# A change to a kernel

A Trainium2 kernel in raw Bass. Each change is traced through the code before it is run; then its result is given, and at the end why.

## The inputs

From the reference program:

~~~python
D_MODEL = 2048
BATCH = 1
SEQ = 256
DEPTH = 1
MEM_LEN = 256
GRID_W = 64
N_MIXERS = 4
GROUP_W = D_MODEL // N_MIXERS
ML_HEADS = 4
ML_DH = GROUP_W // ML_HEADS
ML_CHUNK = 64
ML_CONV = 3
HG_HEADS = 4
HG_DK = GROUP_W // HG_HEADS
HG_CHUNK = 16
FN_GROUPS = 4
FN_CH = GROUP_W // FN_GROUPS
NA_HEADS = 8
NA_DH = GROUP_W // NA_HEADS
NA_KH = 8
NA_KW = 16
XA_HEADS = 4
XA_DH = D_MODEL // XA_HEADS
MOE_GROUPS = 4
MOE_PER_GROUP = 8
MOE_EXPERTS = MOE_GROUPS * MOE_PER_GROUP
MOE_TOPK = 2
MOE_FF = D_MODEL // 4
MOE_BLOCK = 128
EPS = 1e-6
F32 = jnp.float32
IN_SIZES = (GROUP_W, GROUP_W, GROUP_W, GROUP_W, 4 * ML_HEADS,
            GROUP_W, GROUP_W, GROUP_W, GROUP_W, GROUP_W,
            GROUP_W,
            GROUP_W, GROUP_W, GROUP_W)
IN_W = 13 * GROUP_W + 4 * ML_HEADS
kernel_name = 'hybrid_parallel_heads_hmoe_encoder'
_drawn_inputs = setup_inputs
def setup_inputs(seed: int = 0) -> dict:
    key = jax.random.key(seed)
    ks = jax.random.split(key, 24)
    nrm = lambda k, shape, scale: jax.random.normal(k, shape, F32) * scale
    gain = lambda k, shape: 1.0 + 0.02 * jax.random.normal(k, shape, F32)
    gate_base = jnp.tile(jnp.concatenate([jnp.zeros((ML_HEADS,), F32), jnp.linspace(3.0, 6.0, ML_HEADS, dtype=F32)]), 2)
    dsc = D_MODEL ** -0.5
    return {
        'x': nrm(ks[0], (BATCH, SEQ, D_MODEL), 1.0),
        'mem': nrm(ks[1], (BATCH, MEM_LEN, D_MODEL), 1.0),
        'norm_mix': gain(ks[2], (DEPTH, D_MODEL)),
        'norm_cross': gain(ks[3], (DEPTH, D_MODEL)),
        'norm_ffn': gain(ks[4], (DEPTH, D_MODEL)),
        'norm_final': gain(ks[5], (D_MODEL,)),
        'norm_mem': gain(ks[6], (D_MODEL,)),
        'w_in': nrm(ks[7], (DEPTH, D_MODEL, IN_W), dsc),
        'mlstm_conv': nrm(ks[8], (DEPTH, ML_CONV, 2 * GROUP_W), ML_CONV ** -0.5),
        'mlstm_gate_bias': gate_base[None, :] + nrm(ks[9], (DEPTH, 4 * ML_HEADS), 0.1),
        'hgrn_lower_bound': nrm(ks[10], (DEPTH, GROUP_W), 0.1),
        'na_rpb': nrm(ks[11], (DEPTH, NA_HEADS, 2 * NA_KH - 1, 2 * NA_KW - 1), 0.05),
        'group_gain': gain(ks[12], (DEPTH, D_MODEL)),
        'w_out': nrm(ks[13], (DEPTH, D_MODEL, D_MODEL), dsc),
        'xa_wq': nrm(ks[14], (DEPTH, D_MODEL, D_MODEL), dsc),
        'xa_wk': nrm(ks[15], (DEPTH, D_MODEL, D_MODEL), dsc),
        'xa_wv': nrm(ks[16], (DEPTH, D_MODEL, D_MODEL), dsc),
        'xa_wo': nrm(ks[17], (DEPTH, D_MODEL, D_MODEL), dsc),
        'moe_router_group': nrm(ks[18], (DEPTH, D_MODEL, MOE_GROUPS), dsc),
        'moe_router_expert': nrm(ks[19], (DEPTH, D_MODEL, MOE_EXPERTS), dsc),
        'moe_w1': nrm(ks[20], (DEPTH, MOE_EXPERTS, D_MODEL, MOE_FF), dsc),
        'moe_w3': nrm(ks[21], (DEPTH, MOE_EXPERTS, D_MODEL, MOE_FF), dsc),
        'moe_w2': nrm(ks[22], (DEPTH, MOE_EXPERTS, MOE_FF, D_MODEL), MOE_FF ** -0.5),
    }
def setup_inputs(seed=0):
    import zlib
    import numpy as np
    out = dict(_drawn_inputs(seed))
    spreads = {}
    factors = {'norm_cross': 8.0, 'norm_final': 7.543, 'norm_mem': 8.0, 'na_rpb': 2.695, 'norm_ffn': 8.0}
    for name, (base, spread) in spreads.items():
        noise = np.random.default_rng([zlib.crc32(name.encode()), seed]).standard_normal(out[name].shape)
        drawn = base * np.exp(spread * noise) if base else spread * noise
        out[name] = jnp.asarray(drawn.astype(out[name].dtype))
    for name, factor in factors.items():
        out[name] = (out[name] * factor).astype(out[name].dtype)
    return out
~~~

## The kernel

This version passes the check below. Parts that the changes do not touch are left out, as marked.

~~~python
from contextlib import ExitStack
import numpy as np
import concourse.bass as bass
from concourse import mybir
ALU = mybir.AluOpType
ACT = mybir.ActivationFunctionType
AX = mybir.AxisListType
F32 = mybir.dt.float32
I32 = mybir.dt.int32
U32 = mybir.dt.uint32
U8 = mybir.dt.uint8
F32R = mybir.dt.float32r
P = 128
D = 2048
KT = D // P
T = 256
NT = T // P
GW = 512
NH = 4
CH = 4
NCH = KT // CH
RING_A = 4
# ... lines 23 to 42 left out
W_IN = [
# ... lines 44 to 49 left out
G_IN = len(W_IN)
G_WK, G_WV, G_WO, G_WQ, G_XO = G_IN, G_IN + 4, G_IN + 8, G_IN + 12, G_IN + 16
HG_LEVELS = 8
HG_LEAD = 3
G_ML = 7
NA_CHUNKS = [(3,), (4, 5), (6, 7), (8, 9), (10, 11), (12, 13), (14,), (15,)]
# ... lines 56 to 82 left out
    before = (c[:, None] < c[None, :]) * 1.0
# ... lines 84 to 101 left out
def flat(v):
    if len(v.shape) == 3:
        return v.rearrange("p a b -> p (a b)")
    return v.rearrange("p a b c -> p (a b c)")
# ... lines 106 to 109 left out
def program(nc, ins, out, dbg=None):
    dbg = dbg or {}
    with ExitStack() as ctx:
# ... lines 113 to 117 left out
        arena = Arena(sb("arena", [P, 202 * 256]))
        def at_r(name, kib, shape):
            return nc.alloc_sbuf_tensor_at(name, shape, F32R, offset=base + int(kib * 1024))
        ident = sb("ident", [P, P])
        cols = sb("cols", [P, 104])
        table = sb("table", [1, 128], I32)
        diag = sb("diag", [P, NT, P])
# ... lines 125 to 128 left out
        ps = ctx.enter_context(nc.psum_tensor("ps", [P, 8, 512], F32))
        h = arena(0, NT, D)
        ring_a = [arena(16 + 8 * i, CH, 512) for i in range(RING_A)]
# ... lines 132 to 145 stand in the diff
        buf["q"], buf["k"] = arena(128, NH, T), arena(132, NH, T)
        buf["mv"] = arena(136, NT, NH, P + 1)
        o = 140.25
        for n in ("mo", "hq", "hff", "hfb", "hi", "hg", "fu", "nq", "nk", "nv"):
# ... lines 150 to 178 left out
        yml = arena(124, NT, GW)
        fa = arena(112, NT, NH, 2, P)
# ... lines 181 to 187 stand in the diff
        qT = arena(80, KT, T)
        xp = [arena(128 + 2 * i, NT, T) for i in range(XA_H)]
# ... lines 190 to 202 left out
        before, ones, iota, iotap = (routec[:, 0:P], routec[:, P:2 * P], routec[:, 2 * P:2 * P + SLOTS],
                                     routec[:, 2 * P + SLOTS:])
# ... lines 205 to 233 left out
        S = {}
# ... lines 235 to 249 left out
        s_ring = [sem(f"ring_a{i}") for i in range(RING_A)]
        s_up = [[sem(f"ring_up{m}_{i}") for i in range(ECH)] for m in range(2)]
        s_dn = [sem(f"ring_dn{i}") for i in range(ECH)]
        block = ctx.enter_context(nc.Block())
# ... lines 254 to 260 stand in the diff
            else:
                base = G_IN + 4 * ((g - G_IN) // 4)
                w, c0 = ins[w_src[base]][0], 512 * (g - base)
            return w[i * CH * P:(i + 1) * CH * P, c0:c0 + 512].rearrange("(c p) n -> p c n", p=P)
# ... lines 265 to 271 left out
        def _(sp):
            for j in range(NT):
                sp.dma_start(x0[:, j, :], ins["x"][0, j * P:(j + 1) * P, :]).then_inc(S["x_half0" if j == 0 else "x_half1"], 16)
            sp.dma_start(ident[:], ins["c_eye"]).then_inc(S["eye_in"], 16)
            for n, name in enumerate(["norm_mix", "norm_cross", "norm_ffn", "norm_mem", "group_gain"]):
                src = ins[name] if name == "norm_mem" else ins[name][0]
                sp.dma_start(rows[n * KT:(n + 1) * KT, :], src.rearrange("(k p) -> k p", p=P)).then_inc(S["rows_in"], 16)
            sp.dma_start(rows[80:104, :], ins["mlstm_conv"][0].rearrange("t (c p) -> (t c) p", p=P)).then_inc(S["rows_in"], 16)
            sp.dma_start(ffn_gain[:], ins["norm_ffn"][0].rearrange("(p k) -> p k", k=KT)).then_inc(S["ffn_in"], 16)
            def load_dense(g):
                for i in range(NCH):
                    c = g * NCH + i
                    if c >= RING_A:
                        sp.wait_ge(S["chunk_used"], c - RING_A + 1)
                    sp.dma_start(ring_a[i], dense_chunk(g, i)).then_inc(s_ring[i], 16)
            for g in range(4):
                load_dense(g)
                if g == 0:
                    with nc.allow_non_contiguous_dma(reason="gate columns"):
                        sp.dma_start(wg, ins["w_in"][0][:, G_COL:G_COL + 16].rearrange("(c p) n -> p c n", p=P)).then_inc(S["wg_in"], 16)
                        sp.dma_start(gbias, ins["mlstm_gate_bias"][0].rearrange("(k h) -> h k", h=NH)).then_inc(S["gbias_in"], 16)
                    sp.dma_start(mem, ins["mem"][0].rearrange("(j p) d -> p j d", p=P)).then_inc(S["mem_in"], 16)
                    sp.dma_start(mixc, ins["c_mix"]).then_inc(S["cmix_in"], 16)
                    sp.dma_start(arena(188.25, 5 * 256), ins["c_dft"]).then_inc(S["cdft_in"], 16)
                    sp.dma_start(hmask_f, ins["c_masks"]).then_inc(S["cmask_in"], 16)
            for g in range(4, G_WO):
                load_dense(g)
            def load_up(e, n, m, i):
                if not (isinstance(n, int) and n == 0):
                    sp.wait_ge(S["up_used0" if m == 0 else "up_used1"], n * ECH + (i + 1 - ECH))
                sp.dma_start(ring_up[m][i], up_chunk(e, m, i)).then_inc(s_up[m][i], 16)
            def load_down(e, n, i):
                if not (isinstance(n, int) and n == 0):
                    sp.wait_ge(S["dn_used"], n * ECH + (i + 1 - ECH))
                sp.dma_start(ring_dn[i], down_chunk(e, i)).then_inc(s_dn[i], 16)
            def load_expert(e, n):
                for m in range(2):
                    for i in range(ECH):
# ... lines 310 to 318 stand in the diff
                sp.dma_start(wr[:, :, 0:NG], ins["moe_router_group"][0].rearrange("(c p) n -> p c n", p=P)).then_inc(S["wr_in"], 16)
                sp.dma_start(wr[:, :, NG:], ins["moe_router_expert"][0].rearrange("(c p) n -> p c n", p=P)).then_inc(S["wr_in"], 16)
            sp.dma_start(routec, ins["c_route"]).then_inc(S["route_in"], 16)
# ... lines 322 to 324 left out
            sp.wait_ge(S["chunk_used"], (G_XO + 4) * NCH)
# ... lines 326 to 329 left out
            sp.wait_ge(S["tab_dve"], 3)
# ... lines 331 to 335 left out
            sp.wait_ge(S["c_tp"], 1)
            sp.dma_start(fgain, ins["norm_final"].rearrange("(a d) -> a d", a=1).to_broadcast([P, D])).then_inc(S["fgain_in"], 16)
            for j in range(NT):
                sp.wait_ge(S["fin_dve"], j + 1)
                sp.dma_start(out[0, j * P:(j + 1) * P, :], res[:, j, :]).then_inc(S["out_done"], 16)
            sp.wait_ge(S["out_done"], 16 * NT)
        @block.gpsimd
        def _(pool):
            nc.gpsimd.memset(gone, 1.0).then_inc(S["pool_step"], 1)
            nc.gpsimd.memset(buf["mv"][:, :, :, P:P + 1], 1.0).then_inc(S["pool_step"], 1)
# ... lines 346 to 352 left out
                nc.gpsimd.tensor_tensor(cut(hqk[s % 2]), cut(he[s % 2]), cut(buf["hff" if w == 0 else "hfb"]),
                                        ALU.mult).then_inc(S["h_mulk"], 1)
# ... lines 355 to 372 left out
        def _(pe):
            mm = nc.tensor.matmul
            def turn(n, src, scales, part=range(KT // 2)):
                for kk in part:
                    q = n * (KT // 2) + kk
                    if q >= 4:
                        pe.wait_ge(S["tp_act" if q % 2 == 0 else "tp_dve"], (q - 4) // 2 + 1)
                    o_ = bank(4 + kk % 4, 2, NT, P)
                    for u in range(2):
                        for j in range(NT):
                            k = 2 * kk + u
                            last = mm(o_[:, u, j, :], src[:, j, k * P:(k + 1) * P], scales[j], start=True, stop=True)
                    last.then_inc(S["tp_pe"], 1)
            def turn_split(n, src, scales, part=range(KT // 2)):
                for kk in part:
                    q = n * (KT // 2) + kk
                    if kk >= 4:
                        pe.wait_ge(S["ts_hi"], q - 3)
                        pe.wait_ge(S["ts_lo"], q - 3)
                    o_ = bank(4 + kk % 4, 2, NT, P)
                    for u in range(2):
                        for j in range(NT):
                            k = 2 * kk + u
                            last = mm(o_[:, u, j, :], src[:, j, k * P:(k + 1) * P], scales[j], start=True, stop=True)
                    last.then_inc(S["ts_pe"], 1)
            def turned_split(n, chunk):
                pe.wait_ge(S["ts_hi"], n * (KT // 2) + CH // 2 * (chunk + 1))
                pe.wait_ge(S["ts_lo"], n * (KT // 2) + CH // 2 * (chunk + 1))
            def group_turned(g0, n, turn_, at):
                pe.wait_ge(S["proj_a"], g0 + n + 1)
                pe.wait_ge(S["proj_b"], g0 + n + 1)
                turn_(at, h, [ident[:]] * 2, part=(2 * n, 2 * n + 1))
            def dense_split(g, feature_major, act, part=range(NCH)):
                b0 = 2 * (g % 2)
                a_hi, a_lo = act
                for i in part:
                    if i == 0 and g >= 2:
                        pe.wait_ge(S["proj_a"], g - 1)
                        pe.wait_ge(S["proj_b"], g - 1)
                    n_split, hi_ring = split_chunk(g, i)
                    for c in range(CH):
                        k, half = i * CH + c, 2 * n_split + c // 2
                        if c % 2 == 0:
                            pe.wait_ge(S["w_lo"], half + 1)
                        hi, lo = hi_ring[half % 4][:, c % 2, :], w_lo[i][:, c, :]
                        if feature_major:
                            for n in range(4):
                                o_ = ps[:, b0 + n // 2, (n % 2) * T:(n % 2 + 1) * T]
                                cut = slice(n * P, (n + 1) * P)
                                mm(o_, hi[:, cut], a_hi[:, k, :], start=(k == 0 and n % 2 == 0), stop=False, skip_group_check=True)
                                mm(o_, hi[:, cut], a_lo[:, k, :], start=False, stop=False, skip_group_check=True)
                                last = mm(o_, lo[:, cut], a_hi[:, k, :], start=False, stop=(k == KT - 1), skip_group_check=True)
                        else:
                            for j in range(NT):
                                o_, rows_ = ps[:, b0 + j, :], slice(j * P, (j + 1) * P)
                                mm(o_, a_hi[:, k, rows_], hi, start=(k == 0), stop=False)
# ... lines 429 to 453 stand in the diff
            for j in range(NT):
# ... lines 455 to 465 left out
            def ml_gates():
# ... lines 467 to 474 left out
                pe.wait_ge(S["silu_act"], 2)
                pe.wait_ge(S["pool_step"], 2)
                pe.wait_ge(S["proj_a"], 3)
                pe.wait_ge(S["proj_b"], 3)
# ... lines 479 to 489 left out
            def ml_values(hd):
                for w in range(2):
                    pe.wait_ge(S["ml_sw"], 2 * hd + w + 1)
                    if hd >= 1:
                        pe.wait_ge(S["ml_y"], hd)
# ... lines 495 to 498 left out
                    for j, tile, u, a, z in parts:
# ... lines 500 to 506 stand in the diff
                    x_hi, x_lo = split[G_IN]
# ... lines 508 to 520 left out
                if G_ML <= g < G_ML + NH:
# ... lines 522 to 530 stand in the diff
                for g in range(NH):
# ... lines 532 to 551 stand in the diff
            pe.wait_ge(S["hp_act"], 8)
            pe.wait_ge(S["silu_act"], 4)
            for hd in range(NH):
                for u in range(NT):
                    last = mm(bank(4 + u, NH, P)[:, hd, :], hqk[1][:, hd, u * P:(u + 1) * P],
                              buf["hq"][:, hd, u * P:(u + 1) * P], start=True, stop=True)
            last.then_inc(S["h_pe"], 1)
# ... lines 559 to 565 stand in the diff
                    pe.wait_ge(S["h_cp"], s)
                qk = hqk[s % 2]
                b0 = 6 - 2 * (s % 2)
# ... lines 569 to 578 left out
            for j in range(NT):
                for hd in range(NH):
                    for u in range(NT):
                        last = mm(bank(4 + j, NH, P)[:, hd, :], decay_to[:, u, hd, j * P:(j + 1) * P],
                                  buf["hi"][:, u, hd * P:(hd + 1) * P], start=(u == 0), stop=(u == NT - 1))
# ... lines 584 to 590 stand in the diff
                    pe.wait_ge(S["h_oev"], 2)
# ... lines 592 to 612 left out
                for u in range(2):
                    for s in range(NT):
                        last = mm(bank(6, 2, NA_D)[:, u, :], npt[:, u, s, :], buf["nv"][:, s, (2 * i + u) * NA_D:(2 * i + u + 1) * NA_D],
                                  start=(s == 0), stop=(s == NT - 1))
# ... lines 617 to 639 stand in the diff
                for j in range(NT):
                    for c in range(NH):
                        last = mm(bank(4 + hd, NT, T)[:, j, :], qT[:, 4 * hd + c, j * P:(j + 1) * P], kT[:, 4 * hd + c, :],
# ... lines 643 to 673 left out
            pe.wait_ge(S["xs_od"], XA_H)
# ... lines 675 to 684 stand in the diff
                    last = mm(bank(4, NT, 36)[:, j, :], xT[:, k_, j * P:(j + 1) * P], wr[:, k_, :], start=(k_ == 0), stop=(k_ == KT - 1))
# ... lines 686 to 704 left out
            mm(ps[0:1, 6, P:2 * P], ost, ident[:], start=True, stop=True).then_inc(S["r_pe"], 1)
# ... lines 706 to 809 left out
        def _(act):
            fn = nc.scalar.activation
            steps, calls = [0], [0]
            def step(ins_):
                steps[0] += 1
                ins_.then_inc(S["act_step"], 1)
                act.wait_ge(S["act_step"], steps[0])
# ... lines 817 to 831 left out
            def turned(n, dst, gain, part=range(KT // 2)):
                for kk in part[::2]:
                    act.wait_ge(S["tp_pe"], n * (KT // 2) + kk + 1)
                    for u in range(2):
                        k = 2 * kk + u
                        last = fn(dst[:, k, :], ps[:, 4 + kk % 4, u * T:(u + 1) * T], ACT.Copy, scale=cols[:, gain * KT + k:gain * KT + k + 1])
                    last.then_inc(S["tp_act"], 1)
            def turned_hi(n, dst, gain, part=range(KT // 2)):
                for kk in part:
                    act.wait_ge(S["ts_pe"], n * (KT // 2) + kk + 1)
                    for u in range(2):
                        k = 2 * kk + u
                        last = fn(dst[:, k, :], ps[:, 4 + kk % 4, u * T:(u + 1) * T], ACT.Copy, scale=cols[:, gain * KT + k:gain * KT + k + 1])
                    last.then_inc(S["ts_hi"], 1)
            def high(g, part):
                for i in part:
                    act.wait_ge(s_ring[i], 16 * (g + 1))
                    if g * NCH + i >= 2:
                        act.wait_ge(S["chunk_used"], g * NCH + i - 1)
                    n, hi_ring = split_chunk(g, i)
                    for u in range(2):
                        fn(hi_ring[(2 * n + u) % 4][:], ring_a[i][:, 2 * u:2 * u + 2, :], ACT.Copy).then_inc(S["w_hi"], 1)
# ... lines 854 to 906 left out
            def ml_normaliser(hd):
                if hd >= 1:
                    act.wait_ge(S["ml_y"], hd)
                for w in range(2):
                    act.wait_ge(S["ml_pv"], 2 * hd + w + 1)
                    fn(st[:, 44 + 2 * w:46 + 2 * w], bank(7 if w == 0 else 5, NT, P + 1)[:, :, P], ACT.Abs).then_inc(S["ml_den"], 1)
            for g in range(G_IN + 1):
# ... lines 914 to 917 left out
                if g == 1:
                    act.wait_ge(S["mem_in"], 16)
                    act.wait_ge(S["ts_lo"], KT // 2)
# ... lines 921 to 924 left out
                if G_ML < g <= G_ML + NH:
# ... lines 926 to 955 stand in the diff
            act.wait_ge(S["h_o"], 1)
            fn(y[:, 0, GW:2 * GW], ps[:, 4, :], ACT.Copy).then_inc(S["h_oev"], 1)
            rsqrt(NT * NH)
            rsqrt(NT)
            for m in range(NA_H // 2 * NT):
                act.wait_ge(S["na_max"], m + 1)
                if m >= 1:
                    act.wait_ge(S["na_t"], m)
# ... lines 964 to 985 stand in the diff
                    if n < 4:
                        high(g0 + n, (0, 1))
                    if n >= 2:
# ... lines 989 to 997 stand in the diff
            def xa_exp(hd):
# ... lines 999 to 1004 left out
            def xa_turned(hd):
                act.wait_ge(S["xs_t"], hd + 1)
                fn(flat(xpt[hd]), ps[:, 4 + hd, :], ACT.Copy).then_inc(S["xs_tev"], 1)
            def xa_out_hi(hd):
                b0 = 2 * (hd % 2)
                act.wait_ge(S["xs_o"], hd + 1)
                fn(split[G_XO][0][:, 4 * hd:4 * hd + 4, :].rearrange("p c t -> p (c t)"), flat(ps[:, b0:b0 + 2, :]), ACT.Copy).then_inc(S["xs_oa"], 1)
# ... lines 1012 to 1025 left out
            xa_turned(2)
            xa_out_hi(1)
# ... lines 1028 to 1037 stand in the diff
            for j in range(NT):
                step(fn(gexp, logit[:, j, 0:NG], ACT.Exp, bias=negm[:, j:j + 1], accum_out=gsum[:, j:j + 1]))
            act.wait_ge(S["r_dve"], 2)
            fn(vdif, vdif, ACT.Exp).then_inc(S["r_act"], 1)
            act.wait_ge(S["ffn_in"], 16)
            for k in range(0, KT, 2):
                act.wait_ge(S["g_pe"], k + 1)
                fn(xsT[:, k, 0:SLOTS], ps[:, 4 + k % 4, :], ACT.Copy, scale=ffn_gain[:, k:k + 1]).then_inc(S["g_act"], 1)
            act.wait_ge(S["sg_pe"], 1)
            fn(flat(selgT), flat(ps[:, 4:6, :]), ACT.Copy).then_inc(S["sg_act"], 1)
# ... lines 1048 to 1051 left out
            def up_out(n, m):
# ... lines 1053 to 1055 left out
                fn(up_ev[:, m, :], ps[:, m, :], ACT.Copy).then_inc(S["ev_g" if m == 0 else "ev_u"], 1)
            def silu(n):
# ... lines 1058 to 1060 left out
                fn(flat(sg), flat(bank(2, ECH, EB)), ACT.Silu).then_inc(S["e_sg"], 1)
# ... lines 1062 to 1111 left out
        def _(dve):
            V = nc.vector
            steps, calls, norms = [0], [0], [0]
            def step(ins_):
                steps[0] += 1
                ins_.then_inc(S["dve_step"], 1)
                dve.wait_ge(S["dve_step"], steps[0])
# ... lines 1119 to 1136 left out
            def turned(n, dst, gain, part=range(KT // 2)):
                for kk in part[1::2]:
                    dve.wait_ge(S["tp_pe"], n * (KT // 2) + kk + 1)
                    for u in range(2):
                        k = 2 * kk + u
                        last = V.tensor_scalar(dst[:, k, :], ps[:, 4 + kk % 4, u * T:(u + 1) * T],
                                               cols[:, gain * KT + k:gain * KT + k + 1], None, ALU.mult)
                    last.then_inc(S["tp_dve"], 1)
            def turned_lo(n, dst, hi, gain, part=range(KT // 2)):
                for kk in part:
                    dve.wait_ge(S["ts_hi"], n * (KT // 2) + kk + 1)
                    for u in range(2):
                        k = 2 * kk + u
                        last = V.scalar_tensor_tensor(dst[:, k, :], ps[:, 4 + kk % 4, u * T:(u + 1) * T],
                                                      cols[:, gain * KT + k:gain * KT + k + 1], hi[:, k, :].bitcast(F32),
                                                      ALU.mult, ALU.subtract)
                    last.then_inc(S["ts_lo"], 1)
            def low(g, part):
                for i in part:
                    n, hi_ring = split_chunk(g, i)
                    for u in range(2):
                        dve.wait_ge(S["w_hi"], 2 * n + u + 1)
                        V.tensor_tensor(w_lo[i][:, 2 * u:2 * u + 2, :], ring_a[i][:, 2 * u:2 * u + 2, :],
                                        hi_ring[(2 * n + u) % 4][:].bitcast(F32), ALU.subtract).then_inc(S["w_lo"], 1)
            def dense_out(g, dst, scale=1.0):
                dve.wait_ge(S["chunk_used"], NCH * (g + 1))
                src = ps[:, 2 * (g % 2) + 1, :] if len(dst.shape) == 2 else bank(2 * (g % 2) + 1, NH, P)
                (V.tensor_copy(dst, src) if scale == 1.0 else V.tensor_scalar(dst, src, scale, None, ALU.mult)).then_inc(S["proj_b"], 1)
            def dense_add(g, n):
                dve.wait_ge(S["chunk_used"], NCH * (g + 1))
                for j in range(NT):
                    hv = h[:, j, GW * n:GW * (n + 1)]
# ... lines 1169 to 1175 stand in the diff
                for j in range(NT):
                    last = V.tensor_scalar(yv[:, j, :], yv[:, j, :], st[:, 24 + j:25 + j], None, ALU.mult)
                last.then_inc(S["y_done"], 1)
            def w_in_out(g, name, fm, _, scale):
# ... lines 1180 to 1189 left out
                if g == 1:
                    dve.wait_ge(S["proj_a"], 2)
                    dve.wait_ge(S["proj_b"], 2)
# ... lines 1193 to 1258 left out
            def ml_output(hd):
# ... lines 1260 to 1268 left out
                last.then_inc(S["ml_y"], 1)
            for g in range(G_IN + 1):
# ... lines 1271 to 1274 left out
                if g == 1:
                    dve.wait_ge(S["ts_pe"], KT // 2)
# ... lines 1277 to 1281 left out
                    dve.wait_ge(S["cmix_in"], 16)
                if G_ML < g <= G_ML + NH:
# ... lines 1284 to 1297 stand in the diff
            dve.wait_ge(S["proj_b"], G_IN)
# ... lines 1299 to 1320 stand in the diff
            def decay(s):
                w, half = s // HG_LEVELS, 1 << (s % HG_LEVELS)
# ... lines 1323 to 1327 left out
                if w == 0:
                    V.tensor_tensor(e0_, mid, b0_, ALU.subtract)
                    V.tensor_tensor(e1_, b1_, mid, ALU.subtract).then_inc(S["h_sub"], 1)
                else:
                    V.tensor_tensor(e0_, b0_, mid, ALU.subtract)
                    V.tensor_tensor(e1_, mid, b1_, ALU.subtract).then_inc(S["h_sub"], 1)
# ... lines 1334 to 1341 left out
            def scores(s):
# ... lines 1343 to 1345 left out
                b0 = 6 - 2 * (s % 2)
                if lev == HG_LEVELS - 1:
                    o_ = decay_to[:, w, :, P:2 * P] if w == 0 else decay_to[:, w, :, 0:P]
                    V.tensor_copy(o_, bank(b0, NH, P)).then_inc(S["h_cp"], 1)
                else:
                    for u in range(NT):
                        last = V.copy_predicated(decay_to[:, u, :, u * P:(u + 1) * P], bc_mid(hmask[:, w, lev, :], NH), bank(b0 + u, NH, P))
# ... lines 1353 to 1358 stand in the diff
            last.then_inc(S["h_cp"], 1)
            for s in range(2 * HG_LEVELS):
# ... lines 1361 to 1366 stand in the diff
                    g = G_WK + (s - 1 + HG_LEAD) // NCH
                    dense_out(g, flat(kT[:, 4 * (g - G_WK) + 2:4 * (g - G_WK) + 4, :]))
            scores(2 * HG_LEVELS - 1)
            dve.wait_ge(S["h_o"], 1)
            V.tensor_copy(y[:, 1, GW:2 * GW], ps[:, 5, :]).then_inc(S["h_oev"], 1)
# ... lines 1372 to 1378 stand in the diff
            for j in range(NT):
                yj = yh[:, j, :].rearrange("p (h d) -> p h d", h=NH)
                last = V.tensor_tensor(yj, yj, bc_last(st[:, 24 + NH * j:24 + NH * (j + 1)], P), ALU.mult)
            step(last)
            dve.wait_ge(S["silu_act"], 5)
            step(V.tensor_tensor(yh, yh, buf["hg"], ALU.mult))
            group_norm(1)
            for m in range(NA_H // 2 * NT):
# ... lines 1387 to 1391 left out
                V.tensor_tensor(grid(ns), grid(ps[:, 4::3, 0:T]), win.unsqueeze(1).unsqueeze(1).to_broadcast([P, 2, 4, GRID_W]),
                                ALU.add).then_inc(S["na_m"], 1)
# ... lines 1394 to 1401 stand in the diff
                    c0 = 3 * GW + (2 * i + u) * NA_D
                    V.tensor_scalar(y[:, j, c0:c0 + NA_D], bank(6, 2, NA_D)[:, u, :], st[:, 44 + u:45 + u], None, ALU.mult).then_inc(S["na_y"], 1)
                if m in NA_OUT:
                    n = NA_OUT[m]
                    dense_out(G_WV + n, v[:, 1, GW * n:GW * (n + 1)])
# ... lines 1407 to 1418 stand in the diff
                for n in range(first, 5):
                    if n < 4:
                        low(g0 + n, (0, 1))
                    if n >= 1:
                        dense_add(g0 + n - 1, n - 1)
                    if n >= 2:
# ... lines 1425 to 1433 stand in the diff
            def xa_max(hd):
# ... lines 1435 to 1447 left out
            def xa_out_lo(hd):
                b0 = 2 * (hd % 2)
                heads = lambda x: x[:, 4 * hd:4 * hd + 4, :].rearrange("p c t -> p (c t)")
                dve.wait_ge(S["xs_oa"], hd + 1)
                V.tensor_tensor(heads(split[G_XO][1]), flat(ps[:, b0:b0 + 2, :]), heads(split[G_XO][0]).bitcast(F32),
                                ALU.subtract).then_inc(S["xs_od"], 1)
# ... lines 1454 to 1465 left out
            xa_out_lo(0)
            xa_diag(3)
# ... lines 1468 to 1475 stand in the diff
            dve.wait_ge(S["route_in"], 16)
# ... lines 1477 to 1668 left out
~~~

## The check

Each version is built for the chip and then run in the instruction-level simulator with its race detector on. The run must end, and the outputs must be finite and agree with the reference within bounds. A version can fail by a data race, a semaphore race, a deadlock, NaN or inf, wrong values, a read of memory that it has not written, or a refusal by the build. The simulator fills memory that was never written with NaN and refuses most reads of bytes that still belong to an earlier tile.

## Change 1, to the kernel above

~~~diff
--- before.py
+++ after.py
@@ -132,14 +132,14 @@
         w_lo = [at_r(f"w_lo{i}", 16 + 8 * i, [P, CH, 512]) for i in range(RING_A)]
         w_hi = [[at_r(f"w_hi{n}{i}", kib + 4 * i, [P, CH // 2, 512]) for i in range(4)] for n, kib in enumerate((0, 168))]
         split = {G_IN: (at_r("x_hi", 64, [P, KT, T]), at_r("x_lo", 48, [P, KT, T])),
-                 G_WO: (at_r("y_hi", 136, [P, KT, T]), at_r("y_lo", 64, [P, KT, T])),
+                 G_WK: (at_r("m_hi", 96, [P, KT, T]), at_r("m_lo", 128, [P, KT, T])),
+                 G_WO: (at_r("y_hi", 136, [P, KT, T]), at_r("y_lo", 96, [P, KT, T])),
                  G_WQ: (at_r("q_hi", 152, [P, KT, T]), at_r("q_lo", 48, [P, KT, T])),
                  G_XO: (at_r("o_hi", 136, [P, KT, T]), at_r("o_lo", 64, [P, KT, T]))}
         xT = arena(48, KT, T)
-        memT = arena(64, KT, T)
         mem = arena(80, NT, D)
         y = mem
-        kT = arena(96, KT, T)
+        kT = arena(64, KT, T)
         x0 = arena(112, NT, D)
         v = arena(112, NT, D)
         buf = {}
@@ -181,7 +181,7 @@
         hb = [arena(48, NH, T), arena(52, NH, T)]
         hqk = [arena(56, NH, T), arena(60, NH, T)]
         he = [arena(112, NH, T), arena(116, NH, T)]
-        htmp = arena(120, NH, T)
+        htmp = [arena(120, NH, T), arena(56, NH, T)]
         hone = arena(124, T)
         nbias = [arena(144.25, 2, T), arena(146.25, 2, T)]
         ns, npr, npt = arena(148.25, 2, T), arena(150.25, 2, T), arena(152.25, 2, NT, P)
@@ -254,7 +254,7 @@
         w_src = {G_WK: "xa_wk", G_WV: "xa_wv", G_WO: "w_out", G_WQ: "xa_wq", G_XO: "xa_wo"}
         g1, g3, g2 = ins["moe_w1"][0], ins["moe_w3"][0], ins["moe_w2"][0]
         def split_chunk(g, i):
-            return (g * NCH + i, w_hi[0]) if g < G_IN else ((g - G_WO + G_IN) * NCH + i, w_hi[1])
+            return g * NCH + i, w_hi[0 if g < G_WO else 1]
         def dense_chunk(g, i):
             if g < G_IN:
                 w, c0 = ins["w_in"][0], W_IN[g][2]
@@ -310,9 +310,10 @@
                         load_up(e, n, m, i)
                 for i in range(ECH):
                     load_down(e, n, i)
-            sp.wait_ge(S["chunk_used"], G_IN * NCH)
+            load_dense(G_WO)
+            sp.wait_ge(S["chunk_used"], G_WO * NCH)
             sp.dma_start(h, ins["x"][0].rearrange("(j p) d -> p j d", p=P)).then_inc(S["x_in"], 16)
-            for g in range(G_WO, G_XO + 4):
+            for g in range(G_WO + 1, G_XO + 4):
                 load_dense(g)
             sp.wait_ge(S["xs_o"], XA_H)
             with nc.allow_non_contiguous_dma(reason="router columns"):
@@ -429,25 +430,6 @@
                                 mm(o_, a_hi[:, k, rows_], lo, start=False, stop=False)
                                 last = mm(o_, a_lo[:, k, rows_], hi, start=False, stop=(k == KT - 1))
                     last.then_inc(S["chunk_used"], 1)
-            def dense(g, feature_major, act, part=range(NCH)):
-                b0 = 2 * (g % 2)
-                for i in part:
-                    if i == 0 and g >= 2:
-                        pe.wait_ge(S["proj_a"], g - 1)
-                        pe.wait_ge(S["proj_b"], g - 1)
-                    pe.wait_ge(s_ring[i], 16 * (g + 1))
-                    for c in range(CH):
-                        k = i * CH + c
-                        if feature_major:
-                            for n in range(4):
-                                last = mm(ps[:, b0 + n // 2, (n % 2) * T:(n % 2 + 1) * T], ring_a[i][:, c, n * P:(n + 1) * P],
-                                          act[:, k, :], start=(k == 0 and n % 2 == 0), stop=(k == KT - 1),
-                                          skip_group_check=True)
-                        else:
-                            for j in range(NT):
-                                last = mm(ps[:, b0 + j, :], act[:, k, j * P:(j + 1) * P], ring_a[i][:, c, :],
-                                          start=(k == 0), stop=(k == KT - 1))
-                    last.then_inc(S["chunk_used"], 1)
             pe.wait_ge(S["eye_in"], 16)
             pe.wait_ge(S["rows_in"], 16 * 6)
             mm(ps[:, 0, 0:104], rows[0:104, :], ident[0:104, 0:104], start=True, stop=True).then_inc(S["cols_pe"], 1)
@@ -500,7 +482,7 @@
                         last = mm(o_[:, j, :], msw[w][:, tile, :], buf["mv"][:, u, hd, :], start=a, stop=z)
                     last.then_inc(S["ml_pv"], 1)
             for g, (name, fm, _, _) in enumerate(W_IN):
-                if g >= 1:
+                if 1 <= g < G_IN - 1:
                     dense_split(g, fm, split[G_IN])
                 if g == 3:
                     pe.wait_ge(S["wg_lo"], 1)
@@ -522,9 +504,11 @@
                     ml_values(g - G_ML)
                 if G_ML - 1 <= g < G_ML - 1 + NH:
                     ml_scores(g - G_ML + 1)
+            last_in = lambda i: dense_split(G_IN - 1, W_IN[-1][1], split[G_IN], part=[i])
+            last_in(0)
             pe.wait_ge(S["cdft_in"], 16)
-            pe.wait_ge(S["proj_a"], G_IN)
-            pe.wait_ge(S["proj_b"], G_IN)
+            pe.wait_ge(S["proj_a"], G_IN - 1)
+            pe.wait_ge(S["proj_b"], G_IN - 1)
             pe.wait_ge(S["ml_y"], NH)
             pe.wait_ge(S["ml_den"], 2 * NH)
             for j in range(NT):
@@ -532,20 +516,24 @@
                     last = mm(bank(4 + 2 * j + g // 2, 2, 2 * P)[:, g % 2, :], buf["fu"][:, g, j * P:(j + 1) * P], dft_c,
                               start=True, stop=True)
             last.then_inc(S["fn_pe"], 1)
+            last_in(1)
             pe.wait_ge(S["fn_act"], 1)
             pe.wait_ge(S["fn_dve"], 1)
             pe.wait_ge(S["mem_in"], 16)
             pe.wait_ge(S["diag_dve"], 2)
-            turn(0, mem, [diag[:, j, :] for j in range(NT)])
-            pe.wait_ge(S["tp_act"], 4)
-            pe.wait_ge(S["tp_dve"], 4)
+            m_scales = [diag[:, j, :] for j in range(NT)]
+            turn_split(1, mem, m_scales, part=range(4))
+            last_in(2)
+            turn_split(1, mem, m_scales, part=range(4, 8))
+            last_in(3)
+            turned_split(1, NCH - 1)
             for j in range(NT):
                 for n, (tab, u) in enumerate([(0, 0), (0, 1), (1, 0), (1, 1)]):
                     last = mm(ps[:, 4 + j, :], dft_t[:, tab, u, j * P:(j + 1) * P], fa[:, u, :, tab, :],
                               start=(n == 0), stop=(n == 3))
             last.then_inc(S["fn_pe"], 1)
             for c in range(HG_LEAD):
-                dense(G_WK, True, memT, part=[c])
+                dense_split(G_WK, True, split[G_WK], part=[c])
             pe.wait_ge(S["fn_act"], 2)
             pe.wait_ge(S["fn_dve"], 2)
             pe.wait_ge(S["hp_dve"], 3)
@@ -559,7 +547,7 @@
             for s in range(2 * HG_LEVELS):
                 w, lev = s // HG_LEVELS, s % HG_LEVELS
                 g, c = G_WK + (s + HG_LEAD) // NCH, (s + HG_LEAD) % NCH
-                dense(g, g < G_WV, memT, part=[c])
+                dense_split(g, g < G_WV, split[G_WK], part=[c])
                 pe.wait_ge(S["h_mulq"], s + 1)
                 pe.wait_ge(S["h_mulk"], s + 1)
                 if s >= 1:
@@ -584,7 +572,7 @@
             last.then_inc(S["h_o"], 1)
             def chunk_of_wv(part):
                 for c in part:
-                    dense(G_WV + c // NCH, False, memT, part=[c % NCH])
+                    dense_split(G_WV + c // NCH, False, split[G_WK], part=[c % NCH])
             for m in range(NA_H // 2 * NT):
                 i, j = m // NT, m % NT
                 if m == 0:
@@ -617,23 +605,23 @@
                 last.then_inc(S["na_o"], 1)
             pe.wait_ge(S["y_done"], 3)
             pe.wait_ge(S["na_y"], 16)
-            turn_split(1, y, [ident[:]] * 2, part=range(4))
+            turn_split(2, y, [ident[:]] * 2, part=range(4))
             for i in range(NCH):
-                turned_split(1, i)
+                turned_split(2, i)
                 dense_split(G_WO, False, split[G_WO], part=[i])
                 if i == 1:
                     pe.wait_ge(S["y_done"], 4)
                 if i < 2:
-                    turn_split(1, y, [ident[:]] * 2, part=(2 * i + 4, 2 * i + 5))
+                    turn_split(2, y, [ident[:]] * 2, part=(2 * i + 4, 2 * i + 5))
             for n in range(1, 4):
                 dense_split(G_WO + n, False, split[G_WO])
                 if n >= 1:
-                    group_turned(G_WO, n - 1, turn_split, 2)
+                    group_turned(G_WO, n - 1, turn_split, 3)
             for i in range(NCH):
-                pe.wait_ge(S["ts_lo"], 2 * KT // 2 + 2 * (i + 1))
+                turned_split(3, i)
                 dense_split(G_WQ, True, split[G_WQ], part=[i])
                 if i == 0:
-                    group_turned(G_WO, 3, turn_split, 2)
+                    group_turned(G_WO, 3, turn_split, 3)
             def xa_scores(hd):
                 pe.wait_ge(S["proj_a"], G_WQ + hd + 1)
                 pe.wait_ge(S["proj_b"], G_WQ + hd + 1)
@@ -675,10 +663,10 @@
             for n in range(4):
                 dense_split(G_XO + n, False, split[G_XO])
                 if n >= 1:
-                    group_turned(G_XO, n - 1, turn, 1)
-            group_turned(G_XO, 3, turn, 1)
-            pe.wait_ge(S["tp_act"], 8)
-            pe.wait_ge(S["tp_dve"], 8)
+                    group_turned(G_XO, n - 1, turn, 0)
+            group_turned(G_XO, 3, turn, 0)
+            pe.wait_ge(S["tp_act"], 4)
+            pe.wait_ge(S["tp_dve"], 4)
             pe.wait_ge(S["wr_in"], 32)
             for j in range(NT):
                 for k_ in range(KT):
@@ -926,30 +914,43 @@
                     ml_normaliser(g - G_ML - 1)
                 if G_ML <= g < G_ML + NH:
                     ml_decays(g - G_ML)
-                if 1 <= g < G_IN:
+                if 1 <= g < G_IN - 1:
                     high(g, (2, 3))
-            act.wait_ge(S["fn_pe"], 1)
-            fn(fa[:, 0].rearrange("p g c n -> p (g c n)"), flat(ps[:, 4:6, :]), ACT.Copy).then_inc(S["fn_act"], 1)
-            turned(0, memT, 3)
+                if g == G_IN - 1:
+                    act.wait_ge(S["fn_pe"], 1)
+                    fn(fa[:, 0].rearrange("p g c n -> p (g c n)"), flat(ps[:, 4:6, :]), ACT.Copy).then_inc(S["fn_act"], 1)
+                    high(g, (2,))
+                    turned_hi(1, split[G_WK][0], 3, part=range(4))
+                    high(g, (3,))
+                    turned_hi(1, split[G_WK][0], 3, part=range(4, 8))
+                    high(G_WK, (0,))
+            act.wait_ge(S["ml_y"], NH)
+            gates_f = [flat(buf[name]) for name in ("hff", "hfb")]
+            for w in range(2):
+                fn(flat(htmp[w]), gates_f[w], ACT.Abs).then_inc(S["hp_act"], 1)
+            for w in range(2):
+                act.wait_ge(S["hp_act"], w + 1)
+                fn(flat(htmp[w]), flat(htmp[w]), ACT.Exp, scale=-1.0).then_inc(S["hp_act"], 1)
+            high(G_WK, (1,))
+            for w in range(2):
+                act.wait_ge(S["hp_act"], w + 3)
+                fn(flat(htmp[w]), flat(htmp[w]), ACT.Ln, bias=1.0).then_inc(S["hp_act"], 1)
             act.wait_ge(S["fn_pe"], 2)
             fn(y[:, 0, 2 * GW:3 * GW], ps[:, 4, :], ACT.Copy).then_inc(S["fn_act"], 1)
-            for w, name in enumerate(("hff", "hfb")):
-                f = flat(buf[name])
-                if w == 1:
-                    act.wait_ge(S["hp_act"], 4)
-                act.wait_ge(S["ml_y"], NH)
-                fn(flat(htmp), f, ACT.Abs).then_inc(S["hp_act"], 1)
-                act.wait_ge(S["hp_act"], 4 * w + 1)
-                fn(flat(htmp), flat(htmp), ACT.Exp, scale=-1.0).then_inc(S["hp_act"], 1)
-                act.wait_ge(S["hp_act"], 4 * w + 2)
-                fn(flat(htmp), flat(htmp), ACT.Ln, bias=1.0).then_inc(S["hp_act"], 1)
+            high(G_WK, (2,))
+            for w in range(2):
                 act.wait_ge(S["hp_dve"], w + 1)
-                fn(f, flat(htmp), ACT.Exp).then_inc(S["hp_act"], 1)
+                fn(gates_f[w], flat(htmp[w]), ACT.Exp).then_inc(S["hp_act"], 1)
+            high(G_WK, (3,))
             for _ in range(2):
                 rsqrt(NT)
+            def high_of(c):
+                if c < 2 * KT:
+                    high(G_WK + c // NCH, (c % NCH,))
             for s in range(2 * HG_LEVELS):
                 act.wait_ge(S["h_sub"], s + 1)
                 fn(flat(he[s % 2]), flat(he[s % 2]), ACT.Exp).then_inc(S["h_exp"], 1)
+                high_of(s + HG_LEAD + 1)
                 if (s + HG_LEAD) % NCH == 3:
                     g = G_WK + (s + HG_LEAD) // NCH
                     dense_out(g, flat(kT[:, 4 * (g - G_WK):4 * (g - G_WK) + 2, :]))
@@ -964,22 +965,25 @@
                     act.wait_ge(S["na_r"], m)
                 for u in range(2):
                     fn(npr[:, u, :], ns[:, u, :], ACT.Exp, bias=st[:, 52 + u:53 + u], accum_out=st[:, 54 + u:55 + u]).then_inc(S["na_p"], 1)
+                for c in NA_CHUNKS[m][1:]:
+                    high_of(KT + c)
                 act.wait_ge(S["na_t"], m + 1)
                 if m >= 1:
                     act.wait_ge(S["na_o"], m)
                 fn(npt.rearrange("p u s t -> p (u s t)"), ps[:, 5, :], ACT.Copy).then_inc(S["na_tev"], 1)
+                high_of(KT + NA_CHUNKS[m][-1] + 1)
                 if m in NA_OUT:
                     n = NA_OUT[m]
                     dense_out(G_WV + n, v[:, 0, GW * n:GW * (n + 1)])
             act.wait_ge(S["na_o"], NA_H // 2 * NT)
             act.wait_ge(S["na_y"], 16)
             high(G_WO, (0,))
-            turned_hi(1, split[G_WO][0], 4, part=range(4))
+            turned_hi(2, split[G_WO][0], 4, part=range(4))
             high(G_WO, (1,))
-            turned_hi(1, split[G_WO][0], 4, part=(4, 5))
+            turned_hi(2, split[G_WO][0], 4, part=(4, 5))
             rsqrt(NT)
             high(G_WO, (2,))
-            turned_hi(1, split[G_WO][0], 4, part=(6, 7))
+            turned_hi(2, split[G_WO][0], 4, part=(6, 7))
             high(G_WO, (3,))
             def groups(g0, turned_, *args, first=0):
                 for n in range(first, 5):
@@ -989,9 +993,9 @@
                         turned_(*args, part=range(2 * n - 4, 2 * n - 2))
                     if n < 4:
                         high(g0 + n, (2, 3))
-            groups(G_WO, turned_hi, 2, split[G_WQ][0], 1, first=1)
+            groups(G_WO, turned_hi, 3, split[G_WQ][0], 1, first=1)
             high(G_WQ, (0, 1))
-            turned_hi(2, split[G_WQ][0], 1, part=range(6, 8))
+            turned_hi(3, split[G_WQ][0], 1, part=range(6, 8))
             high(G_WQ, (2, 3))
             squares(h, arena(184, D))
             rsqrt(NT)
@@ -1028,10 +1032,10 @@
             xa_turned(3)
             xa_out_hi(2)
             xa_out_hi(3)
-            groups(G_XO, turned, 1, xT, 2)
+            groups(G_XO, turned, 0, xT, 2)
             act.wait_ge(S["proj_a"], G_XO + 4)
             act.wait_ge(S["proj_b"], G_XO + 4)
-            turned(1, xT, 2, part=range(6, 8))
+            turned(0, xT, 2, part=range(6, 8))
             squares(h)
             rsqrt(NT)
             act.wait_ge(S["r_dve"], 1)
@@ -1169,7 +1173,7 @@
                     V.tensor_tensor(hv, ps[:, 2 * (g % 2) + j, :], hv, ALU.add).then_inc(S["proj_a" if j == 0 else "proj_b"], 1)
             def group_norm(m):
                 yv = y[:, :, GW * m:GW * (m + 1)]
-                gtmp = arena(128, NT, GW)
+                gtmp = arena(164.25, NT, GW)
                 step(V.tensor_tensor(gtmp, yv, yv, ALU.mult))
                 step(V.tensor_reduce(st[:, 0:NT], gtmp, AX.X, ALU.add))
                 rsqrt(NT, 1.0 / GW)
@@ -1284,14 +1288,22 @@
                     ml_output(g - G_ML - 1)
                 if G_ML <= g < G_ML + NH:
                     ml_weights(g - G_ML)
-                if 1 <= g < G_IN:
+                if 1 <= g < G_IN - 1:
                     low(g, (2, 3))
-            dve.wait_ge(S["fn_pe"], 1)
-            V.tensor_copy(fa[:, 1].rearrange("p g c n -> p (g c n)"), flat(ps[:, 6:8, :])).then_inc(S["fn_dve"], 1)
-            turned(0, memT, 3)
-            dve.wait_ge(S["ml_y"], NH)
-            dve.wait_ge(S["silu_act"], 3)
-            step(V.tensor_tensor(y[:, :, 0:GW], yml, buf["mo"], ALU.mult))
+                if g == G_IN - 1:
+                    dve.wait_ge(S["ml_y"], NH)
+                    dve.wait_ge(S["silu_act"], 3)
+                    step(V.tensor_tensor(yml, yml, buf["mo"], ALU.mult))
+                    dve.wait_ge(S["fn_pe"], 1)
+                    V.tensor_copy(fa[:, 1].rearrange("p g c n -> p (g c n)"), flat(ps[:, 6:8, :])).then_inc(S["fn_dve"], 1)
+                    low(g, (2,))
+                    turned_lo(1, split[G_WK][1], split[G_WK][0], 3, part=range(4))
+                    low(g, (3,))
+                    turned_lo(1, split[G_WK][1], split[G_WK][0], 3, part=range(4, 8))
+                    low(G_WK, (0,))
+            low(G_WK, (1,))
+            dve.wait_ge(S["ts_pe"], KT)
+            step(V.tensor_copy(y[:, :, 0:GW], yml))
             dve.wait_ge(S["fn_pe"], 2)
             V.tensor_copy(y[:, 1, 2 * GW:3 * GW], ps[:, 5, :]).then_inc(S["fn_dve"], 1)
             dve.wait_ge(S["proj_a"], G_IN)
@@ -1299,22 +1311,20 @@
             step(V.memset(hone, 1.0))
             for w, name in enumerate(("hff", "hfb")):
                 f = flat(buf[name])
-                dve.wait_ge(S["hp_act"], 4 * w + 3)
-                step(V.scalar_tensor_tensor(flat(he[w]), f, 0.0, flat(htmp), ALU.min, ALU.subtract))
-                V.tensor_tensor(flat(htmp), flat(he[w]), f, ALU.subtract).then_inc(S["hp_dve"], 1)
+                dve.wait_ge(S["hp_act"], w + 5)
+                step(V.scalar_tensor_tensor(flat(he[w]), f, 0.0, flat(htmp[w]), ALU.min, ALU.subtract))
+                V.tensor_tensor(flat(htmp[w]), flat(he[w]), f, ALU.subtract).then_inc(S["hp_dve"], 1)
+            for w in range(2):
                 for c in range(NH):
                     o_, i_ = hb[w][:, c, :], he[w][:, c, :]
                     if w == 1:
                         o_, i_ = o_[:, ::-1], i_[:, ::-1]
                     last = V.tensor_tensor_scan(o_, hone, i_, 0.0, ALU.mult, ALU.add)
                 step(last)
+                if w == 0:
+                    low(G_WK, (2,))
             dve.wait_ge(S["hp_act"], 8)
             V.tensor_tensor(flat(hqk[1]), flat(buf["hff"]), flat(buf["hfb"]), ALU.add).then_inc(S["hp_dve"], 1)
-            group_norm(0)
-            dve.wait_ge(S["fn_act"], 2)
-            dve.wait_ge(S["fn_dve"], 2)
-            dve.wait_ge(S["y_done"], 1)
-            group_norm(2)
             def halves(x, half):
                 vv = flat(x).rearrange("p (b u t) -> p b u t", u=2, t=half)
                 return vv[:, :, 0, :], vv[:, :, 1, :]
@@ -1353,6 +1363,15 @@
                     last.then_inc(S["h_cp"], 1)
             dve.wait_ge(S["silu_act"], 4)
             decay(0)
+            low(G_WK, (3,))
+            group_norm(0)
+            dve.wait_ge(S["fn_act"], 2)
+            dve.wait_ge(S["fn_dve"], 2)
+            dve.wait_ge(S["y_done"], 1)
+            group_norm(2)
+            def low_of(c):
+                if c < 2 * KT:
+                    low(G_WK + c // NCH, (c % NCH,))
             dve.wait_ge(S["h_pe"], 1)
             for u in range(NT):
                 last = V.tensor_copy(decay_to[:, u, :, u * P:(u + 1) * P], bank(4 + u, NH, P))
@@ -1361,6 +1380,7 @@
                 if s + 1 < 2 * HG_LEVELS:
                     decay(s + 1)
                 queries(s)
+                low_of(s + HG_LEAD + 1)
                 if s >= 1:
                     scores(s - 1)
                 if s >= 1 and (s - 1 + HG_LEAD) % NCH == 3:
@@ -1372,7 +1392,7 @@
             dve.wait_ge(S["h_oev"], 2)
             dve.wait_ge(S["y_done"], 2)
             yh = y[:, :, GW:2 * GW]
-            sq = arena(128, NT, GW)
+            sq = arena(164.25, NT, GW)
             step(V.tensor_tensor(sq, yh, yh, ALU.mult))
             step(V.tensor_reduce(st[:, 0:NT * NH], sq.rearrange("p j (h d) -> p (j h) d", h=NH), AX.X, ALU.add))
             rsqrt(NT * NH, 1.0 / P)
@@ -1394,8 +1414,11 @@
                 dve.wait_ge(S["na_m"], m + 1)
                 step(V.tensor_reduce(st[:, 52:54], ns, AX.X, ALU.max))
                 V.tensor_scalar(st[:, 52:54], st[:, 52:54], -1.0, None, ALU.mult).then_inc(S["na_max"], 1)
+                for c in NA_CHUNKS[m][1:]:
+                    low_of(KT + c)
                 dve.wait_ge(S["na_p"], 2 * m + 2)
                 V.reciprocal(st[:, 44:46], st[:, 54:56]).then_inc(S["na_r"], 1)
+                low_of(KT + NA_CHUNKS[m][-1] + 1)
                 dve.wait_ge(S["na_r"], m + 1)
                 dve.wait_ge(S["na_o"], m + 1)
                 for u in range(2):
@@ -1407,12 +1430,12 @@
             dve.wait_ge(S["na_y"], 16)
             dve.wait_ge(S["y_done"], 3)
             low(G_WO, (0,))
-            turned_lo(1, split[G_WO][1], split[G_WO][0], 4, part=range(4))
+            turned_lo(2, split[G_WO][1], split[G_WO][0], 4, part=range(4))
             low(G_WO, (1,))
-            turned_lo(1, split[G_WO][1], split[G_WO][0], 4, part=(4, 5))
+            turned_lo(2, split[G_WO][1], split[G_WO][0], 4, part=(4, 5))
             group_norm(3)
             low(G_WO, (2,))
-            turned_lo(1, split[G_WO][1], split[G_WO][0], 4, part=(6, 7))
+            turned_lo(2, split[G_WO][1], split[G_WO][0], 4, part=(6, 7))
             low(G_WO, (3,))
             dve.wait_ge(S["x_in"], 16)
             def add_groups(g0, turned_, *args, first=0):
@@ -1425,9 +1448,9 @@
                         turned_(*args, part=range(2 * n - 4, 2 * n - 2))
                     if n < 4:
                         low(g0 + n, (2, 3))
-            add_groups(G_WO, turned_lo, 2, split[G_WQ][1], split[G_WQ][0], 1, first=1)
+            add_groups(G_WO, turned_lo, 3, split[G_WQ][1], split[G_WQ][0], 1, first=1)
             low(G_WQ, (0, 1))
-            turned_lo(2, split[G_WQ][1], split[G_WQ][0], 1, part=range(6, 8))
+            turned_lo(3, split[G_WQ][1], split[G_WQ][0], 1, part=range(6, 8))
             low(G_WQ, (2, 3))
             row_rms()
             step(V.tensor_scalar(st[:, 62:64], st[:, 24:26], XA_D ** -0.5, None, ALU.mult))
@@ -1468,8 +1491,8 @@
             xa_out_lo(1)
             xa_out_lo(2)
             xa_out_lo(3)
-            add_groups(G_XO, turned, 1, xT, 2)
-            turned(1, xT, 2, part=range(6, 8))
+            add_groups(G_XO, turned, 0, xT, 2)
+            turned(0, xT, 2, part=range(6, 8))
             row_rms()
             step(V.tensor_copy(st[:, 40:42], st[:, 24:26]))
             dve.wait_ge(S["r_pe"], 1)
~~~

### Trace

1. Hunks, in order.
- Buffers: `m_hi` 96..112 KiB and `m_lo` 128..144 are new; `y_lo` moves 64 to 96; `kT` moves 96 to 64; `memT` goes.
- `htmp` becomes two tiles, 120..124 and 56..60.
- `split_chunk` counts every group and keeps `w_hi[0]` (0..16) up to `G_WO`.
- Sync: group `G_WO` is loaded before `h`; `h` waits `chunk_used` `G_WO * NCH`.
- PE: `dense` goes; the last input group is cut into `last_in(0..3)`; mem is turned by `turn_split(1, ...)` in banks 4..7; y becomes n=2, WQ n=3, xT n=0 of `tp_*`.
- ACT and DVE: `high`/`low` are spread through the HG and NA loops; `hp_act` is renumbered; `yml` is multiplied in place; `gtmp` and `sq` move from 128 to 164.25.

2. `h` at 0..16 against `w_hi[0]`. With 13 input groups, `G_WK`=13, `G_WV`=17, `G_WO`=21. Could the `h` DMA land on weights still in use? Sync waits `chunk_used` 84, which is every chunk of groups 0..20; group 21 uses `w_hi[1]`. `load_dense(G_WO)` waits at most 84-4+3+1 = 84, so it adds no cycle. DVE reads `x_in` before adding. Closed.

3. Split numbering. `n = g*NCH+i` is consecutive in ACT order: group 12 chunks 2, 3, then WK 0 to 3, `high_of(4..19)`, NA 20..31, then WO. At s=15, `high_of(19)`; m=0 gives 20; m=1 gives 21, then 22; m=6 gives 31; m=7 asks 32 and is dropped. DVE has the same order. `w_hi` 2n+u+1 and `w_lo` half+1 agree. A slot is reused by chunk n+2, and `high` waits `chunk_used` n+1 for it.

4. Deadlock around the last input group. PE: `last_in(0)`, DFT (`fn_pe` 1), `last_in(1)`, wait `fn_act`/`fn_dve` 1, turn 0..3, `last_in(2)`, turn 4..7, `last_in(3)`, `turned_split(1, 3)`, which needs 16. ACT: `fn_pe` 1, copy, `high` 2 (waits 49 chunks, `last_in(0)`), hi 0..3, `high` 3 (50, `last_in(1)`), hi 4..7, `high(G_WK,(0,))` (51, `last_in(2)`). PE's turn kk=4 has q=12 and waits 9, the first of the earlier batch. DVE matches. `ml_y` reaches `NH` at g=11, before this. No cycle.

5. PSUM there: DFT fills banks 4..7, and both halves are evacuated before the turn. `fn_pe` 2 rewrites banks 4 and 5 only after `turned_split(1, 3)`. Group 12 uses banks 0,1 and WK group 13 banks 2,3. Clean.

6. `m_lo` 128..144 covers q, k, mv and most of mo (from 140.25). DVE runs `yml * mo` and then waits `fn_pe` 1, and PE issued that only after `ml_y` and `ml_den`. So the ML reads are over before `turned_lo`. `m_hi` 96..112 is gated by the same `fn_pe` 1; whichever ML tiles sit there are in left-out lines.

7. mem and `y` share 80..96. The copy `y[:, :, 0:GW]` waits `ts_pe` 16, both turns done. ACT's write to `y` waits `fn_pe` 2, issued later on PE. Matmuls complete in program order, as the Trainium skill's TensorE page states. Good.

8. `htmp[1]` at 56..60 lies in `x_lo`, k = 8..11, which is chunk 2. Does ACT's Abs run over it too early? ACT has passed `turned_hi` to kk=7, and PE turned those after `last_in(2)`. Chunk 3 reads 60..64 only. It also equals `hqk[0]`: DVE waits `hp_act` 8 before `decay(0)`, and PE and ACT work at s=0 hangs from that. `hb` and `hqk[1]` come after DVE's `proj` waits for 13 groups.

9. `hp_act`: Abs 1, 2; Exp waits 1, 2 and gives 3, 4; Ln waits 3, 4 and gives 5, 6; DVE waits 5, 6; the last Exps wait `hp_dve` 1, 2 and give 7, 8. `hp_dve` 3 comes after 8. `hone` at 124 overlays `yml`, but its memset follows the stepped copy. `htmp[0]` ends at 124 and `fa` at 120; `he` over `fa` follows `fn_pe` 2.

10. HG loop. ACT between: `high(G_WK,(2,))` needs chunk WK0, whose `low` is in the g=12 trip; `high` 3 needs WK1, whose `low` directly follows the loop. DVE `low` 2 needs ACT `high` 2, issued before ACT waits `hp_dve`. At trip s, `high_of(s+4)` needs relative chunk s+2, run at PE trip s-1, whose `low` came at DVE trip s-2. At s=0 it waits 55, met by the three lead chunks. PE at s=5 (g=15) waits `proj` 14: ACT gives it at s=0, DVE at s=1. No cycle at s=12 or 15 either. `rsqrt` order, two calls before the loop, matches `group_norm(0)` and `(2)`.

11. NA loop. m=1: `high_of(21)` waits c=3, done at m=0; DVE `low_of(21)` stands before its `na_p` wait, so PE can run c=5 before the transposes wherever the left-out lines put it. `high_of(22)` follows `na_t` and needs c=4. DVE's `low_of(22)` blocks only on that. Clear.

12. `gtmp` at 164.25 is 4 KiB, to 168.25: does it hit `w_hi[1][0]` at 168? In `group_norm(3)` the last 256 bytes do. Slot 0 then holds WO chunk 0. DVE reaches it after `turned_lo(2, ..., part=(4, 5))`, whose `ts_pe` comes from a PE turn issued after `dense_split(G_WO, ..., part=[0])`; the reads are over. ACT refills slot 0 with `high(G_WO, (2,))` after `rsqrt(NT)`, which follows the reduce that reads `gtmp`. The overlap is ordered. In the earlier norms the bytes look like `fu`, if each of the tiles from 140.25 is 4 KiB, and `fu` is dead after `fn_pe` 1.

13. `kT` at 64..80 against `x_hi` and `o_lo`. First write at s=0 waits 56 chunks, so `x_hi` is done. `xa_out_lo(hd)` writes `o_lo` k = 4hd..4hd+3, exactly the `kT` rows that `xa_scores(hd)` read, and it follows `xs_o` hd+1. Head slices coincide, so no head overwrites another. `y_lo` over `m_hi` and `y_hi` over `m_lo` wait for PE turns issued after all WV chunks.

14. Renumbered turns. y: n=2, counts 17..24; WQ: n=3, 25..32, with `turned_split(3, i)`. xT: n=0 of `tp_*`, so its first four tiles take no wait; banks 4..7 were evacuated before `xs_od` reached `XA_H`, since the outputs need the transposed probabilities. The ends at 4 fit four steps per engine.

15. Weighing. No fault stands in the printed lines. The riskiest new access is `gtmp` reaching into `w_hi[1][0]`, closed by PE's `turn_split(2, ..., part=(2 * i + 4, 2 * i + 5))` after chunk 0 and by ACT's `rsqrt(NT)` before `high(G_WO, (2,))`. What remains is left-out tiles near 96..112, 128..144 and 64..80. The forecast is a pass.

Verdict before the run: it passes the check (chance of passing: 80 in 100).

### Result

The version failed with a data race.

~~~text
RaceCondition: Single-core race (core 0)
WRITE(m_hi_63) without proper synchronization with prior op WRITE(arena) which is Pool instruction #5, but this WRITE is only synchronized with Pool instructions through #4.
Prior Instruction I-517 :  PL Memset out=[dt.float32@arena_set+26624:[[51712, 128], [1, 256]]] mode=Const constant=1065353216  update:S[pool_step]++1
Current Instruction I-7133 : ACT Activation wait:S[ts_pe]>=5 out=[dt.float32r@m_hi_63_set+2048:[[4096, 128], [1, 256]]] in=[dt.float32@ps_set+2048:[[4096, 128], [1, 256]], 0, dt.float32@cols_set+8:[[104, 128], [1, 1]], 0] func=ActivationFunctionType.Copy 
~~~

## Trying a fix

ACT I-7133 waits `ts_pe` 5, reads bank 4 and scales by `cols` column 8. In `turned_hi` that is n=0, kk=4, gain 0: the turn of x, not of mem, which would wait 13 and take column 56. Yet it writes `m_hi`, at 96+8=104 KiB, where Pool's memset (26624/256=104) is unordered. `G_WK` equals `G_IN`, both 13. The added `G_WK:` entry of `split` has the same key as `G_IN:` and replaces it, so `split[G_IN]` is the mem pair. The two pairs need distinct keys. Likely left-out lines use `split[G_IN]`, so x keeps it. The mem pair moves to `G_WV` (17), a free key, at the entry and all seven printed uses. The remaining keys, 21, 25 and 29, are distinct.

~~~diff
--- before.py
+++ after.py
@@ -133,5 +133,5 @@
         w_hi = [[at_r(f"w_hi{n}{i}", kib + 4 * i, [P, CH // 2, 512]) for i in range(4)] for n, kib in enumerate((0, 168))]
         split = {G_IN: (at_r("x_hi", 64, [P, KT, T]), at_r("x_lo", 48, [P, KT, T])),
-                 G_WK: (at_r("m_hi", 96, [P, KT, T]), at_r("m_lo", 128, [P, KT, T])),
+                 G_WV: (at_r("m_hi", 96, [P, KT, T]), at_r("m_lo", 128, [P, KT, T])),
                  G_WO: (at_r("y_hi", 136, [P, KT, T]), at_r("y_lo", 96, [P, KT, T])),
                  G_WQ: (at_r("q_hi", 152, [P, KT, T]), at_r("q_lo", 48, [P, KT, T])),
@@ -534,5 +534,5 @@
             last.then_inc(S["fn_pe"], 1)
             for c in range(HG_LEAD):
-                dense_split(G_WK, True, split[G_WK], part=[c])
+                dense_split(G_WK, True, split[G_WV], part=[c])
             pe.wait_ge(S["fn_act"], 2)
             pe.wait_ge(S["fn_dve"], 2)
@@ -548,5 +548,5 @@
                 w, lev = s // HG_LEVELS, s % HG_LEVELS
                 g, c = G_WK + (s + HG_LEAD) // NCH, (s + HG_LEAD) % NCH
-                dense_split(g, g < G_WV, split[G_WK], part=[c])
+                dense_split(g, g < G_WV, split[G_WV], part=[c])
                 pe.wait_ge(S["h_mulq"], s + 1)
                 pe.wait_ge(S["h_mulk"], s + 1)
@@ -573,5 +573,5 @@
             def chunk_of_wv(part):
                 for c in part:
-                    dense_split(G_WV + c // NCH, False, split[G_WK], part=[c % NCH])
+                    dense_split(G_WV + c // NCH, False, split[G_WV], part=[c % NCH])
             for m in range(NA_H // 2 * NT):
                 i, j = m // NT, m % NT
@@ -921,7 +921,7 @@
                     fn(fa[:, 0].rearrange("p g c n -> p (g c n)"), flat(ps[:, 4:6, :]), ACT.Copy).then_inc(S["fn_act"], 1)
                     high(g, (2,))
-                    turned_hi(1, split[G_WK][0], 3, part=range(4))
+                    turned_hi(1, split[G_WV][0], 3, part=range(4))
                     high(g, (3,))
-                    turned_hi(1, split[G_WK][0], 3, part=range(4, 8))
+                    turned_hi(1, split[G_WV][0], 3, part=range(4, 8))
                     high(G_WK, (0,))
             act.wait_ge(S["ml_y"], NH)
@@ -1298,7 +1298,7 @@
                     V.tensor_copy(fa[:, 1].rearrange("p g c n -> p (g c n)"), flat(ps[:, 6:8, :])).then_inc(S["fn_dve"], 1)
                     low(g, (2,))
-                    turned_lo(1, split[G_WK][1], split[G_WK][0], 3, part=range(4))
+                    turned_lo(1, split[G_WV][1], split[G_WV][0], 3, part=range(4))
                     low(g, (3,))
-                    turned_lo(1, split[G_WK][1], split[G_WK][0], 3, part=range(4, 8))
+                    turned_lo(1, split[G_WV][1], split[G_WV][0], 3, part=range(4, 8))
                     low(G_WK, (0,))
             low(G_WK, (1,))
~~~

The turn of x goes back to `x_hi` and `x_lo`, as in the passing kernel. The later writes of `m_hi` follow `fn_pe` 1, and PE waits `pool_step` 2 in `ml_gates` before that, so the memset at 104 KiB is ordered. No count and no address changes. The early race hid everything after it: left-out tiles near 96..112 and 128..144 KiB and the new HG and NA order run for the first time. A pass is likelier than not. Chance of passing: 77 in 100.

The patched version passed the check.

The pass confirms that separate keys for the x and mem pairs are enough. It does not test the eight edits one by one, and the patched version was not run on a chip. The patch cures the fault and gives up nothing of the change. Another unused key would do. "all seven printed uses": nine uses on seven lines. "no address changes": x's do. The try guessed at left-out `split[G_IN]` lines; that `ml_gates` orders the memset rests on its likely being `gone`'s.

## Why change 1 failed

In a Python dict display, the later of two equal keys wins, and the constants line `G_WK, G_WV, G_WO, G_WQ, G_XO = G_IN, ...` makes two of them equal. Before the change `split` had no `G_WK` entry, and mem was turned into the plain tile `memT`.

A chip would be harmed (not run): the code puts x and the ones in the same bytes, so either order destroys one. The low part of x also lands at 128..144, over `buf["q"]`, `buf["k"]` and `buf["mv"]`.

The trace in hindsight. No step put the two dict keys side by side. Step 2 worked out "With 13 input groups, `G_WK`=13", and 13 input groups means `G_IN` is 13 as well. Step 1 listed `m_hi` and `m_lo` as new tiles without asking what `split[G_IN]` then returned. The constants line and both dict entries were printed, so step 15's "No fault stands in the printed lines" was false, and the remaining doubt did not lie only in the left-out tiles.

Steps 8 and 13 took x to be in 48..80, which is false in the failing version. Step 4's batching was safe only for separate tiles: with the alias, turn kk=6 and 7 rewrite k=12..15, and PE issues those turns before `last_in(3)` reads the same k of x. Step 6 freed 128..144 of the ML tiles but not of the x operand then lying there. Its statements that the ML reads are over before `turned_lo` and that `m_hi` is gated by `fn_pe` 1 were false too: with the alias, the turn of x writes both tiles long before `fn_pe` 1, and the reported write waits only for `ts_pe` 5.

The overlap noted in step 12, which was judged ordered, is unchanged in the patched version, which passed.

To carry over. When a change adds an entry to a dict keyed by computed constants, evaluate every key to a number: an equal key silently replaces the earlier entry and redirects all of its readers and writers.
